# A change to a kernel

A Trainium2 kernel in raw Bass. Each change is traced through the code before it is run; then its result is given, and at the end why.

## The inputs

From the reference program:

~~~python
D_MODEL = 1024
BATCH = 1
SEQ = 256
DEPTH = 1
DEC_BATCH = 8
DEC_SEQ = 4
PAST_LEN = 1024
PAGE_SIZE = 128
MLA_HEADS = 8
MLA_NOPE = 64
MLA_ROPE = 32
MLA_V = 64
Q_LORA = 384
KV_LORA = 256
MLA_SCALE = (MLA_NOPE + MLA_ROPE) ** -0.5
DSA_HEADS = 8
DSA_KV_HEADS = 2
DSA_HEAD_DIM = 64
DSA_SCALE = DSA_HEAD_DIM ** -0.5
IDX_HEADS = 8
IDX_DIM = 64
IDX_ROPE = 32
IDX_TOPK_MAX = 256
IDX_W_SCALE = (IDX_HEADS * IDX_DIM) ** -0.5
REL_BUCKETS = 32
REL_MAX_DIST = 128
PEER_HEADS = 8
PEER_NKEYS = 128
PEER_EXPERTS = PEER_NKEYS * PEER_NKEYS
PEER_QDIM = 256
PEER_HALF = PEER_QDIM // 2
PEER_TOPK = 16
PEER_CHUNK = 256
ROPE_THETA = 10000.0
NORM_EPS = 1e-6
Q_BLOCK = 128
SPLITS = (Q_LORA, KV_LORA, MLA_ROPE, DSA_HEADS * DSA_HEAD_DIM, DSA_KV_HEADS * DSA_HEAD_DIM,
          DSA_KV_HEADS * DSA_HEAD_DIM, IDX_HEADS * IDX_DIM, IDX_DIM, IDX_HEADS)
D_IN = sum(SPLITS)
MIX_WIDTH = MLA_HEADS * MLA_V + DSA_HEADS * DSA_HEAD_DIM
kernel_name = 'hybrid_mla_dsa_peer_step'
~~~

The reference program's inputs, by name, type and shape:

~~~text
x_prompt: float32 [1, 256, 1024]
x_sample: float32 [8, 4, 1024]
cache_ckv: float32 [1, 80, 128, 256]
cache_krope: float32 [1, 80, 128, 32]
cache_k: float32 [1, 80, 128, 2, 64]
cache_v: float32 [1, 80, 128, 2, 64]
cache_kidx: float32 [1, 80, 128, 64]
page_table: int32 [8, 8]
rel_bias: float32 [32, 8]
g_attn: float32 [1, 1024]
w_in: float32 [1, 1024, 2024]
g_q: float32 [1, 384]
w_uq: float32 [1, 384, 768]
g_kv: float32 [1, 256]
w_uk: float32 [1, 256, 8, 64]
w_uv: float32 [1, 256, 8, 64]
w_out: float32 [1, 1024, 1024]
g_ffn: float32 [1, 1024]
w_pq: float32 [1, 1024, 2048]
peer_keys: float32 [1, 8, 2, 128, 128]
peer_u: float32 [1, 16384, 1024]
peer_v: float32 [1, 16384, 1024]
g_final: float32 [1024]
~~~

## The kernel

This version passes the check below. Parts that the changes do not touch are left out, as marked.

~~~python
import math
from contextlib import ExitStack
import numpy as np
import concourse.bass as bass
from concourse import mybir
F32 = mybir.dt.float32
U32 = mybir.dt.uint32
I32 = mybir.dt.int32
ALU = mybir.AluOpType
ACT = mybir.ActivationFunctionType
AX = mybir.AxisListType
DM, SEQ, NB, NT, PAST, PAGE = 1024, 256, 8, 4, 1024, 128
NPG = PAST // PAGE
# ... lines 14 to 25 left out
KEYS, EXPERTS, PTOP = 128, 128 * 128, 16
P = [128, 128, NB * NT]
# ... lines 28 to 32 left out
ZC = [512, 512, 512, DIN - 1536]
# ... lines 34 to 43 left out
SHARED = 4800
NW = 2
CW = 256
RU, RV, RD = 7, 9, 4
PAIR = 2
WIDE = 128 // PAIR
RC = 8 * PAIR
GELU_LAG, SUM_LAG, V_LAG = 3, 6, 5
W_IN, W_PQ, W_HEADS, W_PROMPT, W_INDEX, W_MID = 1, 2, 4, 5, 4, {"m": 4, "d": 2}
GB, GRP, BLK, SUB = 4, 2, 256, 4
STEPS = GRP * SUB
CHOOSE, EARLY = 2, 40
# ... lines 56 to 70 stand in the diff
    U_USE.append(U_PLACE[:n].count(U_PLACE[n]))
N_SLOTS = sum(SLOTS)
V_PLACE = [n % RV for n in range(N_SLOTS)]
V_USE = [n // RV for n in range(N_SLOTS)]
V_LAST = [n - RV for n in range(N_SLOTS)]
END_X, END_GUEST, END_ROW = N_SLOTS - 5, N_SLOTS - 4, N_SLOTS - 1
V_END = {END_X: RU, END_GUEST: RU + 1, END_ROW: U_PLACE[N_SLOTS - 7]}
for i, n in enumerate(V_END):
    V_PLACE[n], V_USE[n] = RV + i, 0
for n in (N_SLOTS - 3, N_SLOTS - 2):
# ... lines 81 to 87 stand in the diff
    ctx = ExitStack()
    with ctx:
        def sb(name, shape, dt=F32):
            return ctx.enter_context(nc.sbuf_tensor(name, shape, dt))
        def sem(name):
            return ctx.enter_context(nc.semaphore(name))
# ... lines 94 to 102 left out
        g_ffn = sb("g_ffn_sb", [128, DM])
        g_fin = sb("g_fin_sb", [128, DM])
# ... lines 105 to 115 left out
        more_u = sb("more_u", [128, DM])
# ... lines 117 to 128 left out
        page_sb = small[0:1, 128:128 + NB * NPG].bitcast(I32)
# ... lines 130 to 142 left out
        kr_2 = sb("kr_2", [128, BLK])
# ... lines 144 to 154 stand in the diff
        qp_t = [qb_t, qn_t]
        shared = sb("shared", [128, SHARED])
        used = [0]
        def carve(base, at, parts, *shape):
            n = int(np.prod(shape))
# ... lines 160 to 211 left out
        sc = region("sc", 128, 4, KEYS)
# ... lines 213 to 235 left out
        junk = [z[:, 0:DM], shared[:, 0:DM], shared[0:32, 2 * DM:3 * DM]]
        x_root = [small[0:128, 5 + t:6 + t] for t in range(3)]
        x_in_sb = [x[0], x[1], shared[0:32, DM:2 * DM]]
# ... lines 239 to 242 left out
        acc = ctx.enter_context(nc.psum_tensor("acc", [128, DM], F32))
        xr_even = ctx.enter_context(nc.psum_tensor("xr_even", [128, DM], F32))
        xr = [xr_even[:, :], xr_odd[:, :]]
# ... lines 246 to 256 left out
        def ready(eng, name):
            n = turn[name]
            eng.wait_ge(bank_full[n % NRING], n // NRING + 1)
            return banks[n % NRING]
        def drained(ins, name):
            ins.then_inc(bank_free[turn[name] % NRING], 1)
        def read_done(eng, name):
            n = turn[name]
            eng.wait_ge(bank_free[n % NRING], n // NRING + 1)
        class Signal:
# ... lines 267 to 269 left out
            def send(self, ins, step):
                self.sent += 1
                assert self.at[step] == self.sent, (self.at, step)
                ins.then_inc(self.sem, self.unit)
            def wait(self, eng, step):
                eng.wait_ge(self.sem, self.at[step] * self.unit)
        tiles = [0, 1, 2]
# ... lines 277 to 287 left out
        x_in = [sem(f"x{t}_in") for t in tiles]
# ... lines 289 to 297 stand in the diff
        kv_in = [sem(f"kv_pages{i}_in") for i in range(4)]
# ... lines 299 to 301 left out
        x_root_ready = Signal("x_root_ready", tiles)
        cq_ready = Signal("cq_ready", tiles)
# ... lines 304 to 316 left out
        wexp_ready = Signal("wexp_ready", [0])
# ... lines 318 to 324 stand in the diff
        first_pair_scored = sem("first_two_heads_of_a_quad_scored")
# ... lines 326 to 328 left out
        chain_v, chain_a = sem("vector_chain"), sem("scalar_chain")
# ... lines 330 to 348 left out
        u_in = [sem(f"u{i}_in") for i in range(RU + 2)]
        v_in = [sem(f"v{i}_in") for i in range(RV + len(V_END))]
        dots_done = sem("dots_done")
        spread_done, sums_done = sem("spread_weights_of_quads_done"), sem("sums_of_quads_done")
        bias_s_in = sem("sample_bias_in")
        y_ready = Signal("y_ready", tiles)
        y_square = Signal("square_sums_of_sample_y_ready", [2])
        handovers = {}
        class Experts:
# ... lines 358 to 383 stand in the diff
        V = nc.vector
# ... lines 385 to 387 left out
        def tr(o, i):
            return T.transpose(o, i, ident[0:i.shape[0], 0:i.shape[0]])
        @block.tensor
        def _(pe):
# ... lines 392 to 409 left out
            def next_tiles_z(c, first, end):
                w, o = lodged(pe, "in", c), acc[:, 512 * (c % 2):512 * (c % 2) + ZC[c]]
                if first == 0 and c > 1:
                    z1_kept_done.wait(pe, c - 2)
                for k in range(first, end):
                    i = mm(o, xt_in[1][:, k, :], w[:, k, 0:ZC[c]], k == 0, k == 7)
                if end == 8:
                    z1_done.send(i, c)
            def z_product_of_sample(c):
                w, b = lodged(pe, "in", c), take(pe, ("z2", c))
                for k in range(8):
                    for q in range(4):
                        m = min(128, ZC[c] - 128 * q)
                        i = mm(b[32 * q:32 * q + 32, 0:m], xt_in[2][:, k, :], w[:, k, 128 * q:128 * q + m], k == 0, k == 7)
                full(i, ("z2", c))
            def sum_slot(t, n):
# ... lines 426 to 428 left out
                if u == BASE[t] // PAIR:
                    if t:
                        y_ready.wait(pe, t - 1)
# ... lines 432 to 452 left out
            experts = Experts("PE", sum_slot, SUM_LAG)
            share = experts.share
            def first_turn(c):
                read_done(pe, ("wo", c, 0))
                b = take(pe, ("x2", 0, c))
# ... lines 458 to 460 left out
                full(i, ("x2", 0, c))
# ... lines 462 to 468 stand in the diff
                    full(i, (what, t, c))
            def chunk_wait(key):
                n = CHUNKS.index(key)
                pe.wait_ge(w_in_slot[place(n)], chunk_count(n))
                return wslots[place(n)]
            def heads_part(t):
# ... lines 475 to 496 left out
                b = take(pe, ("qb", t))
                for r in range(HR):
                    i = tr(b[:, r * n:(r + 1) * n], qb_pairs[0:n, r * 128:(r + 1) * 128])
# ... lines 500 to 507 stand in the diff
                b = take(pe, ("qn", t))
# ... lines 509 to 645 left out
            def sample():
# ... lines 647 to 663 left out
                def transposed(kind, e):
                    if kind == "m":
                        pe.wait_ge(lat_in[e % 3], 32 * (e // 3 + 1) * 2 * GB)
# ... lines 667 to 673 left out
                def logits(kind, e):
                    g, last = e // SUB, e % SUB == SUB - 1
# ... lines 676 to 690 left out
                    else:
                        pe.wait_ge(kv_in[e % 4], 16 * (e // 4 + 1) * 2 * GB)
# ... lines 693 to 708 left out
                def attend(kind, e):
                    last = e % SUB == SUB - 1
# ... lines 711 to 805 left out
            def first_query_product():
                pe.wait_ge(first_pq_in, 32)
                pe.wait_ge(keys_in, 16)
                for h, part in enumerate("ab"):
                    b = take(pe, ("pq", part, 0))
                    for q in range(2):
                        for k in range(8):
                            i = mm(b[:, q * 128:(q + 1) * 128], first_pq[h][:, k, q * 128:(q + 1) * 128], xt[0][:, k, :], k == 0, k == 7)
                    full(i, ("pq", part, 0))
                    next_tiles_z(1, 4 + h, 5 + h)
                    read_done(pe, ("pq", part, 0))
                    b = take(pe, ("sc", part, 0))
                    for q in range(2):
                        i = mm(b[:, q * 128:(q + 1) * 128], qp_t[0][:, 2 * h + q, :], keys_t[:, 2 * h + q, :])
                    full(i, ("sc", part, 0))
            def query_product(c, t):
                n = P[t]
                b = take(pe, ("pq", c, t))
                for half in range(2 if t == 2 else 0):
                    w = chunk_wait((t, "pq", 2 * c + half))
                    for k in range(8):
                        i = blocks_of_sample(b, half, xt[t][:, k, :], w[:, k, :], k)
                    if half == 0:
                        w_even_used.send(i, (t, "pq", 2 * c))
                        share(W_PQ)
                for q in range(4 if t < 2 else 0):
                    w = lodged(pe, "pq", c)[:, q // 2, :, :] if t == 0 else chunk_wait((t, "pq", 2 * c + q // 2))
                    j = q % 2
                    for k in range(8):
                        i = mm(b[:, q * n:(q + 1) * n], w[:, k, j * 128:(j + 1) * 128], xt[t][:, k, 0:n], k == 0, k == 7)
                    if t and q == 1:
                        w_even_used.send(i, (t, "pq", 2 * c))
                        share(W_PQ)
                full(i, ("pq", c, t))
                if t:
                    share(W_PQ)
                read_done(pe, ("pq", c, t))
                if t == 2:
                    b = take(pe, ("pqt", c, t))
                    full(tr(b[:, 0:128], q_pre[c % 2]), ("pqt", c, t))
                    read_done(pe, ("pqt", c, t))
                if t == 2:
                    quad = ("sc", c // 2, t)
                    b = banks[turn[quad] % NRING] if c % 2 else take(pe, quad)
                    for half in range(2):
                        for j in range(2):
                            g = 32 * (2 * (c % 2) + j)
                            i = mm(b[g:g + 32, half * 128:(half + 1) * 128], qp_t[c % 2][:, 2 * j + half, 0:n],
                                   keys_t[:, 4 * c + 2 * j + half, :])
                    if c % 2:
                        full(i, quad)
                    else:
                        i.then_inc(first_pair_scored, 1)
                    return
                b = take(pe, ("sc", c, t))
                for j in range(4):
                    i = mm(b[0:n, j * 128:(j + 1) * 128], qp_t[c % 2][:, j, 0:n], keys_t[:, 4 * c + j, :])
                full(i, ("sc", c, t))
            pe.wait_ge(first_in, FIRST_IN)
            pe.wait_ge(x_in[0], 16)
# ... lines 866 to 868 left out
            for c in range(4):
                z_product(0, c)
                if c in (1, 2):
                    pe.wait_ge(x_in[c], 16)
# ... lines 873 to 878 left out
            for t in tiles:
# ... lines 880 to 890 left out
                if t == 0:
# ... lines 892 to 894 left out
                    next_tiles_z(1, 2, 3)
# ... lines 896 to 929 stand in the diff
                i = mm(b[32 * q:32 * q + 32, 0:1], sel32, small[:, 12:13])
            full(i, ("ysum",))
        @block.scalar
        def _(act):
            def copy(name, o, i, last=True, scale=1.0):
# ... lines 935 to 946 left out
            def keep_z2(c):
                b, last = ready(act, ("z2", c)), ZC[c] - 384
                copy(None, z2_kept[c][0:96, :], b[0:96, 0:128], False, x_root[2][0:96, :])
                copy(("z2", c), z2_kept[c][96:128, 0:last], b[96:128, 0:last], scale=x_root[2][96:128, :])
            def gelu_slot(t, n):
# ... lines 952 to 955 left out
                act.wait_ge(dots_done, n + 1)
# ... lines 957 to 967 left out
            experts = Experts("Activation", gelu_slot, GELU_LAG)
# ... lines 969 to 973 left out
            def y_root(t):
                n = P[t]
                a = small[0:n, 12:13]
                if t == 2:
                    A.activation(small[:, 14:15], eps, ACT.Sqrt)
# ... lines 979 to 985 stand in the diff
                    b = ready(act, ("ysum",))
                    root_ready.send(A.activation(a, b[:, 0:1], ACT.Sqrt, bias=eps, scale=1.0 / DM), ("y", t))
                    return
                link(A, A.activation(junk, acc[0:n, :], ACT.Square, accum_out=a))
                root_ready.send(A.activation(a, a, ACT.Sqrt, bias=eps[0:n, :], scale=1.0 / DM), ("y", t))
            def split(a, m, n):
                return a.rearrange("p (a b) -> p a b", a=m)[:, :, 0:n]
            def x_evac(what, t):
                o = xt[t]
                for c in range(2):
                    b = ready(act, (what, t, c))
                    copy((what, t, c), o[:, 4 * c:4 * c + 4, :], split(b[:, 0:4 * P[t]], 4, P[t]))
# ... lines 998 to 1004 left out
            def heads_part(t):
# ... lines 1006 to 1017 left out
                copy(None, kk_t[:, r0:r0 + n], b[0:QKD, 256:256 + n], False)
# ... lines 1019 to 1027 stand in the diff
                copy(("qn", t), qn_t[:, :, 0:n], split(b[:, 0:4 * n], 4, n))
                for c in range(2):
                    b = ready(act, ("qq", t, c))
                    if t < 2:
                        copy(("qq", t, c), qq_t[:, 4 * c:4 * c + 4, 0:n], split(b[0:QKD, 0:4 * n], 4, n))
# ... lines 1033 to 1050 left out
            def prompt(t):
# ... lines 1052 to 1081 left out
                def values():
                    b = ready(act, ("uv", t))
                    copy(("uv", t), mix_t[t][:, 0:4, :], b[:, :].rearrange("p (a b) -> p a b", b=128))
# ... lines 1085 to 1113 left out
            def sample():
# ... lines 1115 to 1139 left out
                def outputs(kind, e):
                    k = ready(act, (kind + "spt", e))
                    last = e % SUB == SUB - 1
# ... lines 1143 to 1159 left out
                for kind in "md":
# ... lines 1161 to 1163 left out
                    for e in range(STEPS):
# ... lines 1165 to 1176 left out
                        share(W_MID[kind])
                    factors(kind, 1)
# ... lines 1179 to 1185 stand in the diff
                g = gt[:, h:h + m, :]
                act.wait_ge(gate_sub, CHOSEN[t] + p + 1)
                A.activation(g, g, ACT.Exp, scale=1.0 if t else small[:, 4:5]).then_inc(gate_exp, 1)
            def queries(c, t):
                name = ("pq", c, t)
                b = ready(act, name)
                if t == 2:
                    copy(name, q_pre[c % 2], b[:, 0:128])
                    name = ("pqt", c, t)
                    b = ready(act, name)
                if c > 1 and t == 2:
                    if c == 2:
                        act.wait_ge(first_pair_scored, 1)
                    else:
                        ready(act, ("sc", 0, t))
                elif c > 1:
                    ready(act, ("sc", c - 2 if t or c > 2 else "b", t))
                copy(name, qp_t[c % 2][:, :, 0:P[t]], split(b[:, 0:4 * P[t]], 4, P[t]))
# ... lines 1204 to 1218 left out
            for t in tiles:
# ... lines 1220 to 1228 left out
                if t:
                    for c in range(4):
                        share(W_IN)
                if t == 0:
                    act.wait_ge(consts_in, CONSTS_IN)
                    b = ready(act, ("x2", 0, 1))
                    for k in range(4):
# ... lines 1236 to 1258 stand in the diff
                        copy(("pq", part, 0), qp_t[0][:, 2 * h:2 * h + 2, :], split(b[:, 0:256], 2, 128))
                    gate_exps(t, 0)
# ... lines 1261 to 1266 left out
                    for c in range(4):
# ... lines 1268 to 1272 left out
                        if c == 1:
                            queries(3, t)
                        experts.advance(CHOOSE)
# ... lines 1276 to 1286 stand in the diff
                k, j = n % RC, n % PAIR if t < 2 else 0
                u = u_ring[U_PLACE[n]]
                dve.wait_ge(u_in[U_PLACE[n]], (U_USE[n] + 1) * 16)
                V.tensor_tensor_reduce(out=u, in0=u, in1=xr[j], scale=1.0, scalar=0.0,
                                       op0=ALU.mult, op1=ALU.add, accum_out=dots[:, k:k + 1]).then_inc(dots_done, 1)
            def replicate(t, slots):
                if t:
                    dve.wait_ge(dots_done, BASE[t])
# ... lines 1295 to 1301 stand in the diff
            def mean_square(src, width, col, junk):
                n = src.shape[0]
                a = small[0:n, col:col + 1]
                link(V, V.tensor_tensor_reduce(out=junk, in0=src, in1=src, scale=1.0, scalar=0.0, op0=ALU.mult,
                                               op1=ALU.add, accum_out=a))
                return V.tensor_scalar(a, a, 1.0 / width, EPS, ALU.mult, ALU.add)
            def norm(src, gain, o, col):
                a = small[0:src.shape[0], col:col + 1]
                return V.scalar_tensor_tensor(out=o, in0=src, scalar=a, in1=gain, op0=ALU.mult, op1=ALU.mult)
            def rms(src, gain, o, step, sig, t):
                square_ready.send(mean_square(src, DM, 4, o), step)
                root_ready.wait(dve, step)
                a = small[0:src.shape[0], 4:5]
                link(V, V.reciprocal(a, a))
                sig.send(norm(src, gain, o, 4), t)
                sig.wait(dve, t)
# ... lines 1318 to 1328 left out
            def finish(t):
                root_ready.wait(dve, ("y", t))
                a = small[:, 12:13]
# ... lines 1332 to 1342 stand in the diff
                if t == 0:
# ... lines 1344 to 1361 left out
                for r in range(HR):
                    i = V.tensor_copy(free(qb_pairs[0:n, r * 128:r * 128 + 1], (64, 2), (1, 64)),
                                      free(zt[0:n, O_QB + r * HD:O_QB + r * HD + 1], (HR * HD, 2), (1, HD)))
                    if r == HR - 1:
# ... lines 1366 to 1374 stand in the diff
                for i in range(3):
                    share(W_HEADS)
# ... lines 1377 to 1386 left out
            def prompt(t):
# ... lines 1388 to 1390 left out
                first = mask
                for g in range(HG[t]):
                    read_done(dve, ("idx", t, g))
                    for j in range(hp):
# ... lines 1395 to 1397 left out
                        first = iscore[:, 0:nk]
# ... lines 1399 to 1404 left out
                def best(r):
                    src = iwork[:, 0:nk] if r else iscore[:, 0:nk]
# ... lines 1407 to 1459 left out
                for n in range(2 * HG[t] + 1 if t else 0):
# ... lines 1461 to 1471 left out
                    share(W_PROMPT)
            def sample():
                wexp_ready.send(V.tensor_tensor(free(wexp[:, 0, 0:1], (32, NB), (NT, NH), (1, NT)),
                                                free(small[0:32, 16:17], (0, NB), (1, NH), (0, NT)),
                                                free(rep[:, 0, 0:1], (32, NB), (NT, NH), (1, NT)), ALU.mult), 0)
                V.memset(q_idx_s[:, :, :], 0.0)
                V.memset(q_rope_s[:, :, :], 0.0)
                link(V, V.memset(qblk[:, :, :], 0.0))
                for g2 in range(KG):
                    q = slice(g2 * 64, g2 * 64 + 64)
                    V.tensor_scalar(free(qblk[q, 0, g2 * 16:g2 * 16 + 1], (32, NB), (NT, HR), (1, NT)),
                                    free(qb_t[q, 0, 0:1], (NT, NB), (128, HR), (1, NT)), DSA_SCALE, None, ALU.mult)
# ... lines 1484 to 1486 left out
                for q in range(GB):
# ... lines 1488 to 1492 left out
                    drained(V.tensor_scalar(relu_s[g], k[:, :], 0.0, wcol[:, g:g + 1], ALU.max, ALU.mult), ("is", b, g))
# ... lines 1494 to 1576 left out
            def top16(score, work, values, index, last=None):
# ... lines 1578 to 1584 left out
                if last:
                    drained(i, last)
# ... lines 1587 to 1595 left out
            def best_keys(t, h0, m, name):
                n, b = 128, ready(dve, name)
                top16([b[0:n, j * 128:(j + 1) * 128] for j in range(2 * m)], [sc[0:n, j, :] for j in range(2 * m)],
                      [sv[0:n, 2 * h0 + j, :] for j in range(2 * m)], [si_u[0:n, 2 * h0 + j, :] for j in range(2 * m)], name)
            def choose(t, p, pause):
# ... lines 1601 to 1653 left out
            def x_turned(t):
                for c in range(2):
                    b = ready(dve, ("x", t, c))
                    drained(V.tensor_tensor(xt_in[t][:, 4 * c:4 * c + 4, :], b[:, 0:4 * P[t]].rearrange("p (a b) -> p a b", a=4),
                                            free(g_turned[:, 4 * c:4 * c + 1], (1, 4), (0, P[t])), ALU.mult), ("x", t, c))
            dve.wait_ge(first_in, FIRST_IN)
            for t in tiles:
                n = P[t]
                dve.wait_ge(x_in[t], 16)
# ... lines 1663 to 1674 left out
            for t in tiles:
# ... lines 1676 to 1681 left out
                    prompt(t)
# ... lines 1683 to 1689 stand in the diff
                    for q in range(4 if t == 2 else 1):
# ... lines 1691 to 1693 left out
                    drained(i, ("wo", c, t))
                    share(W_IN)
                for c in range(2):
                    read_done(dve, ("wo", c, t))
                if t == 0:
# ... lines 1699 to 1718 stand in the diff
                        dve.wait_ge(z1_out, 16)
                        replicate(0, [1])
                        best_keys(t, 0, 1, ("sc", "a", 0))
                        ready(dve, ("pq", "b", 0))
                        choose(t, 0, lambda: None)
# ... lines 1724 to 1739 stand in the diff
            read_done(pool, ("bias", 2))
# ... lines 1741 to 1748 left out
            def fetch_v(n):
# ... lines 1750 to 1754 left out
                if n == END_X:
                    pool.wait_ge(sums_done, BASE[2] // PAIR + 1)
                elif n in V_END:
                    pool.wait_ge(dots_done, max(m for m in range(N_SLOTS) if U_PLACE[m] == V_END[n]) + 1)
                elif n >= RV:
                    pool.wait_ge(sums_done, V_LAST[n] // PAIR + 1)
# ... lines 1761 to 1764 left out
            for t in tiles:
                for j in range(SLOTS[t]):
# ... lines 1767 to 1769 left out
                    if n in (2, 6):
                        ready(pool, ("pq", {2: 1, 6: 2}[n], 0))
                    if n == U_GUESTS[0][0]:
# ... lines 1773 to 1778 stand in the diff
                        out=u_ring[U_PLACE[n]], out_offset=None, in_=inp["peer_u"],
                        in_offset=bass.IndirectOffsetOnAxis(ap=eid[t][:, j:j + 1], axis=0)).then_inc(u_in[U_PLACE[n]], 16)
                    if n >= V_LAG:
                        fetch_v(n - V_LAG)
            for n in range(BASE[2] + SLOTS[2] - V_LAG, BASE[2] + SLOTS[2]):
                fetch_v(n)
        @block.sync
        def _(sp):
            def load(o, i, s):
                sp.dma_start(o, i).then_inc(s, 16)
            def bcast(src, n):
                return bass.AP(src.tensor, src.offset, [[0, 128], [1, n]])
            sp.dma_start(x[0][:, :], inp["x_prompt"][0, 0:128, :]).then_inc(x_in[0], 16)
# ... lines 1792 to 1809 left out
            def chunk(n):
                t, w, c = CHUNKS[n]
                load(wslots[place(n)].rearrange("p k c -> p (k c)"), inp["w_" + w][c, :, :], w_in_slot[place(n)])
            def chunk_used(n):
                t, w, c = CHUNKS[n]
                if c % 2 == 0:
                    w_even_used.wait(sp, CHUNKS[n])
# ... lines 1817 to 1831 stand in the diff
                for name, src in (("ckv", ckv_nat[0:n, t, :]), ("kr", kk[0:n, IDX:QKD]), ("k", zt[0:n, O_KB:O_KB + 128]),
                                  ("v", zt[0:n, O_VB:O_VB + 128]), ("ki", kk[0:n, 0:IDX])):
                    o = out[name + "_p"][t * 128:(t + 1) * 128, :] if t < 2 else out[name + "_s"]
                    sp.dma_start(o, src).then_inc(stored_z, 16)
            def page(table, pg, o, arrived):
                sp.dma_start(o, table[bass.ds(pg, 1), :, :].rearrange("a p c -> p (a c)")).then_inc(arrived, 16)
            def page_id(at):
                return sp.value_load(page_sb[0:1, at], min_val=0, max_val=inp["cache_kv"].shape[0] - 1)
# ... lines 1840 to 1852 left out
            def step_pages(kind, e, ids=None):
                for q in range(GB):
                    for p in range(2):
                        pg = ids[2 * q + p] if ids else page_of[q * NPG + e % SUB * 2 + p]
                        if kind == "m":
                            page(inp["cache_ckv"], pg, nat_c[e % 3][:, q, p, :], lat_in[e % 3])
                            page(inp["cache_krope"], pg, kr_t[e % 3][32 * q:32 * q + 32, p * PAGE:(p + 1) * PAGE], lat_in[e % 3])
                        else:
                            page(inp["cache_kv"], pg, nat_c[(3, 2, 0, 1)[e % 4]][:, q, p, :], kv_in[e % 4])
# ... lines 1862 to 1870 stand in the diff
            lodge_columns("in", 1)
            load(x[1][:, :], inp["x_prompt"][0, 128:256, :], x_in[1])
            load(x_in_sb[2], inp["x_sample"].rearrange("b t d -> (b t) d"), x_in[2])
# ... lines 1874 to 1913 left out
            ready(sp, ("pq", 3, 0))
            chunks(1, "out", 0, 2)
            store_rows(1)
            ready(sp, ("uv", 1))
# ... lines 1918 to 1936 stand in the diff
                sp.dma_start(bias_s[h * NT:(h + 1) * NT, 0:PAST + NT],
# ... lines 1938 to 1941 left out
            for e in range(SUB, STEPS):
# ... lines 1943 to 1948 stand in the diff
                    sp.wait_ge(stored_z, 240)
                    sp.wait_ge(queries_ready, 1)
                elif e < 4:
                    ready(sp, ("mso", STEPS - 4 + e))
                else:
                    ready(sp, ("dso", e - 4))
                step_pages("d", e, ids)
            for c in range(3):
# ... lines 1957 to 1963 stand in the diff
                     bass.AP(inp["g_final"].tensor, inp["g_final"].offset + 256 * q, [[0, 32], [1, 256]]), g_fin_in)
            output(2)
            sp.wait_ge(y_out, 16 * 6)
            sp.wait_ge(stored_z, 240)
def shape_constants():
# ... lines 1969 to 1984 left out
    qb, qt, gr = q // 32, q % NT, np.arange(GRP)
# ... lines 1986 to 2037 left out
def kernel(**inputs):
# ... lines 2039 to 2041 left out
    arrays, inp, cst, out = {}, {}, {}, {}
    laid = laid_out(inputs)
    for name in INPUTS:
        a = np.ascontiguousarray(laid[name])
        arrays[f"in_{name}"] = a
        inp[name] = nc.dram_tensor(f"in_{name}", a.shape, mybir.dt.from_np(a.dtype), kind="ExternalInput").ap()
    inp["peer_u"], inp["peer_v"] = (inp[n].rearrange("l e d -> (l e) d") for n in ("peer_u", "peer_v"))
    for name, a in shape_constants().items():
        arrays[f"const_{name}"] = a
        cst[name] = nc.dram_tensor(f"const_{name}", a.shape, F32, kind="ExternalInput").ap()
    for name, shape in OUTPUTS.items():
# ... lines 2053 to 2061 left out
~~~

## The check

Each version is built for the chip and then run in the instruction-level simulator with its race detector on. The run must end, and the outputs must be finite and agree with the reference within bounds. A version can fail by a data race, a semaphore race, a deadlock, NaN or inf, wrong values, a read of memory that it has not written, or a refusal by the build. The simulator fills memory that was never written with NaN and refuses most reads of bytes that still belong to an earlier tile.

## Change 1, to the kernel above

~~~diff
--- before.py
+++ after.py
@@ -56,15 +56,17 @@
 PRELOADED = 4
 SLOTS = [128, 128, 32]
 BASE = [sum(SLOTS[:t]) for t in range(3)]
-FRONT = 5 * W_IN + 4 * W_HEADS + 8 * W_PQ + 16 * CHOOSE
-SHARES = [16 * CHOOSE, FRONT + 12 + 9 * W_PROMPT, FRONT - 8 * CHOOSE + 3 * W_INDEX + 2 * STEPS * sum(W_MID.values())]
+FRONT = 5 * W_IN + 4 * W_HEADS
+SHARES = [16 * CHOOSE, FRONT + 12 + 9 * W_PROMPT, FRONT + 3 * W_INDEX + 2 * STEPS * sum(W_MID.values()),
+          8 * W_PQ + 16 * CHOOSE, 8 * W_PQ + 8 * CHOOSE]
 PARTS = [[(0, 1), (1, 1), (2, 2), (4, 2), (6, 2)], [(2 * c, 2) for c in range(4)], [(0, 1), (1, 1)]]
 STARTS = [[16 * h for h, _ in p] for p in PARTS]
 CHOSEN = [sum(len(p) for p in PARTS[:t]) for t in range(3)]
-U_GUESTS = [(24, 118), (144, sum(SLOTS) - 1)]
+KEPT_FROM, KEPT_TO = 50, 138
+U_GUESTS = [(24, 84), (144, sum(SLOTS) - 1)]
 U_PLACE, U_LAST, U_USE = [], [], []
 for n in range(sum(SLOTS)):
-    places = [*range(RU), *(RU + i for i, (a, b) in enumerate(U_GUESTS) if a <= n <= b)]
+    places = [*(p for p in range(RU) if p != 1 or not KEPT_FROM <= n < KEPT_TO), *(RU + i for i, (a, b) in enumerate(U_GUESTS) if a <= n <= b)]
     last = {p: max([m for m in range(n) if U_PLACE[m] == p], default=-1) for p in places}
     U_PLACE.append(min(places, key=lambda p: (last[p], p)))
     U_LAST.append(last[U_PLACE[n]])
@@ -81,7 +83,9 @@
     V_LAST[n] = n - RV - 2
     V_PLACE[n], V_USE[n] = V_LAST[n] % RV, V_LAST[n] // RV + 1
 STAIR = 16 + 15 * 8
-FIRST_SLOT = [0, EARLY, 128, 256]
+FIRST_SLOT = [0, EARLY, 66, 114, 128, 144]
+U_AGAIN = min(n for n in range(KEPT_TO, N_SLOTS) if U_PLACE[n] == 1)
+U_KEPT = max(n for n in range(KEPT_FROM) if U_PLACE[n] == 1)
 def free(ap, *dims):
     return bass.AP(ap.tensor, ap.offset, [list(ap.ap[0])] + [list(d) for d in dims])
 def build(nc, inp, cst, out, scr_b, scr_d, scr_s, scr_z1, scr_z2):
@@ -144,11 +148,11 @@
         xt_f = sb("xt", [128, 1024])
         xt = [xt_f[:, 0:8 * P[t]].rearrange("p (k n) -> p k n", k=8) for t in range(3)]
         mix_f = sb("mix_t", [128, 1024])
-        xn2 = mix_f
         mix_t = [mix_f[:, 0:8 * P[t]].rearrange("p (k n) -> p k n", k=8) for t in range(3)]
         ql_f = sb("ql_t", [128, 2048])
         ql_t = ql_f[:, :].rearrange("p (c h n) -> p c h n", c=2, h=NH)
         qq_t = sb("qq_t", [QKD, NH, 128])
+        xn2 = [mix_f, more_u, qq_t[0:32, :, :].rearrange("p h n -> p (h n)")]
         qn_t = sb("qn_t", [128, HR, 128])
         qb_t = sb("qb_t", [128, HR, 128])
         cq_t = qn_t[:, 0:3, :]
@@ -289,9 +293,10 @@
         y_out = sem("y_stored")
         w_in_slot = [sem(f"w_slot{i}_in") for i in range(4)]
         wslots = [f.rearrange("p (k c) -> p k c", k=8) for f in (wflat[:, 0:2048], wflat[:, 2048:4096], zflat[:, :], ql_f[:, :])]
+        yn = mix_f
         PLACES = {(1, "out"): (0, 1, 2, 3), (1, "pq"): (0, 1, 2, 0, 1, 2, 0, 1),
                   (2, "out"): (0, 1, 2, 3), (2, "pq"): (0, 1, 2, 0, 1, 2, 0, 1)}
-        CHUNKS = [(t, w, c) for t in (1, 2) for w, n in (("out", 4), ("pq", 8)) for c in range(n)]
+        CHUNKS = [(t, w, c) for w, n in (("out", 4), ("pq", 8)) for t in (1, 2) for c in range(n)]
         page_ids_in = sem("page_ids_in")
         idx_in = [sem(f"index_pages{b}_in") for b in range(2)]
         lat_in = [sem(f"latent_pages{i}_in") for i in range(3)]
@@ -318,7 +323,7 @@
         sel_ready = Signal("sel_ready", tiles)
         w_even_used = Signal("w_even_used", [c for c in CHUNKS if c[2] % 2 == 0])
         xn2_ready = Signal("xn2_ready", tiles)
-        ROOTS = [("x", 0), ("x", 1), ("x", 2), ("z", 0), ("h", 0), ("z", 1), ("h", 1), ("z", 2), ("y", 0), ("h", 2), ("y", 1),
+        ROOTS = [("x", 0), ("x", 1), ("x", 2), ("z", 0), ("h", 0), ("z", 1), ("h", 1), ("z", 2), ("h", 2), ("y", 0), ("y", 1),
                  ("y", 2)]
         square_ready = Signal("mean_square_ready", [r for r in ROOTS if r[0] != "y"])
         root_ready = Signal("root_ready", ROOTS)
@@ -358,26 +363,24 @@
             def __init__(self, name, slot, lag):
                 self.slot, self.lag, self.done, self.n = slot, lag, 0, 0
                 self.log = handovers[name] = []
-            def front(self, t):
-                self.t, self.weight = t, 0
+            def front(self, stage):
+                self.stage, self.weight = stage, 0
             def share(self, w):
-                if self.t:
+                if self.stage:
                     self.advance(w)
+            def due(self):
+                first, end = FIRST_SLOT[self.stage:self.stage + 2]
+                return first + (end - first) * self.weight // SHARES[self.stage]
             def advance(self, w):
                 self.weight += w
-                self.log.append((self.t, w))
-                assert self.weight <= SHARES[self.t], (self.t, self.weight)
-                first, end = FIRST_SLOT[self.t:self.t + 2]
-                until = first + (end - first) * self.weight // SHARES[self.t] - self.lag
+                self.log.append((self.stage, w))
+                assert self.weight <= SHARES[self.stage], (self.stage, self.weight)
+                self.rest(self.due() - self.lag)
+            def closer(self, lag):
+                self.rest(self.due() - lag)
+            def rest(self, until):
                 while self.n < until:
-                    self.slot(max(self.t - 1, 0), self.n)
-                    self.n += 1
-            def closer(self, lag):
-                first, end = FIRST_SLOT[self.t:self.t + 2]
-                self.rest(self.t - 1, first + (end - first) * self.weight // SHARES[self.t] - lag - BASE[self.t - 1])
-            def rest(self, t, slots=None):
-                while self.n < BASE[t] + (slots or SLOTS[t]):
-                    self.slot(t, self.n)
+                    self.slot(max(t for t in tiles if BASE[t] <= self.n), self.n)
                     self.n += 1
         block = ctx.enter_context(nc.Block())
         T = nc.tensor
@@ -462,7 +465,7 @@
             def transpose_x(t, what):
                 for c in range(2):
                     b = take(pe, (what, t, c))
-                    src = x_in_sb[t] if what == "x" else xn2
+                    src = x_in_sb[t] if what == "x" else xn2[t]
                     for j in range(4):
                         k = 4 * c + j
                         i = tr(b[:, j * P[t]:(j + 1) * P[t]], src[0:P[t], k * 128:(k + 1) * 128])
@@ -500,8 +503,6 @@
                 full(i, ("qb", t))
                 share(W_HEADS)
                 share(W_HEADS)
-                if t == 2:
-                    experts.rest(1, 4)
                 if t == 0:
                     next_tiles_z(0, 1, 3)
                 qrope_ready.wait(pe, t)
@@ -896,34 +897,36 @@
                     first_turn(0)
                     next_tiles_z(1, 3, 4)
                     read_done(pe, ("x2", 0, 0))
-                else:
-                    experts.closer(4)
-                    xn2_ready.wait(pe, t)
-                    transpose_x(t, "x2")
-                    share(W_IN)
-                read_done(pe, ("x2", t, 1))
-                for c in range(4):
-                    if t == 0 and c == 0:
-                        first_query_product()
-                        next_tiles_z(1, 6, 8)
-                        for q in (2, 3):
-                            z_product_of_sample(q)
-                    else:
-                        query_product(c, t)
-                    if t == 1 or t == 2 and c % 2:
-                        for i in range(4):
-                            share(CHOOSE)
-                    elif t == 0 and c == 2:
-                        next_tiles_z(2, 0, 8)
-                        next_tiles_z(3, 0, 8)
-                        for i in range(6):
-                            experts.advance(CHOOSE)
-                if t == 0:
+                    read_done(pe, ("x2", 0, 1))
+                    first_query_product()
+                    next_tiles_z(1, 6, 8)
+                    for q in (2, 3):
+                        z_product_of_sample(q)
+                    for c in range(1, 4):
+                        query_product(c, 0)
+                        if c == 2:
+                            next_tiles_z(2, 0, 8)
+                            next_tiles_z(3, 0, 8)
+                            for i in range(6):
+                                experts.advance(CHOOSE)
                     for i in range(10):
                         experts.advance(CHOOSE)
                 else:
-                    experts.rest(t - 1)
-            experts.rest(2)
+                    share(W_IN)
+            for t in (1, 2):
+                experts.front(t + 2)
+                experts.closer(4)
+                xn2_ready.wait(pe, t)
+                transpose_x(t, "x2")
+                read_done(pe, ("x2", t, 1))
+                for c in range(4):
+                    query_product(c, t)
+                    if t == 1 or c % 2:
+                        for i in range(4):
+                            share(CHOOSE)
+                if t == 1:
+                    experts.rest(BASE[1])
+            experts.rest(N_SLOTS)
             y_square.wait(pe, 2)
             b = take(pe, ("ysum",))
             for q in range(4):
@@ -979,7 +982,7 @@
                 act.wait_ge(sums_done, (BASE[t] + SLOTS[t]) // PAIR)
                 if t:
                     y_ready.wait(act, t - 1)
-                junk = shared[0:n, 2560:2560 + DM] if t else xn2[0:n, :]
+                junk = shared[0:n, 2560:2560 + DM]
                 if t == 2:
                     a = small[:, 12:13]
                     y_square.send(A.activation(shared[:, 2560:2816], acc[:, 0:256], ACT.Square, accum_out=a), 2)
@@ -1019,9 +1022,6 @@
                 copy(("kv", t), kb_t[:, r0:r0 + n], b[:, 384:384 + n])
                 b = ready(act, ("qb", t))
                 copy(("qb", t), qb_t[:, :, 0:n], split(b[:, 0:4 * n], 4, n))
-                if t == 2:
-                    y_root(0)
-                    experts.rest(1, 4)
                 share(W_HEADS)
                 share(W_HEADS)
                 b = ready(act, ("qn", t))
@@ -1179,7 +1179,6 @@
                     folded(kind, 1)
                     if kind == "m":
                         k = ready(act, ("uv", 2))
-                        act.wait_ge(y_out, 16)
                         copy(("uv", 2), mix_t[2][:, 0:4, :], split(k[:, 0:128], 4, 32))
             def gate_exps(t, p):
                 h, m = PARTS[t][p]
@@ -1236,23 +1235,7 @@
                         copy(("x2", 0, 1), xt[0][:, 4 + k, :], b[:, 128 * k:128 * k + 128], k == 3, g_ffn_turned[:, 4 + k:5 + k])
                 root(("h", t))
                 if t:
-                    x_evac("x2", t)
-                if t:
                     share(W_IN)
-                    for c in range(4):
-                        share(W_PQ)
-                        queries(c, t)
-                        share(W_PQ)
-                        if t == 2 and c % 2 == 0:
-                            continue
-                        share(CHOOSE)
-                        share(CHOOSE)
-                        gate_exps(t, c // t)
-                        share(CHOOSE)
-                        share(CHOOSE)
-                    experts.rest(t - 1)
-                    if t == 2:
-                        y_root(1)
                 else:
                     for h, part in enumerate("ab"):
                         b = ready(act, ("pq", part, 0))
@@ -1276,11 +1259,31 @@
                         experts.advance(CHOOSE)
                         if c == 0:
                             keep_z1(3)
-            experts.rest(2)
+            for t in (1, 2):
+                experts.front(t + 2)
+                x_evac("x2", t)
+                for c in range(4):
+                    share(W_PQ)
+                    queries(c, t)
+                    share(W_PQ)
+                    if t == 2 and c % 2 == 0:
+                        continue
+                    share(CHOOSE)
+                    share(CHOOSE)
+                    gate_exps(t, c // t)
+                    share(CHOOSE)
+                    share(CHOOSE)
+                if t == 1:
+                    experts.rest(BASE[1])
+                    y_root(0)
+                    experts.rest(BASE[1] + 4)
+            experts.rest(BASE[2])
+            y_root(1)
+            experts.rest(N_SLOTS)
             y_root(2)
             y_ready.wait(act, 2)
             for q in (2, 3):
-                act.dma_start(out["y_s"][:, 256 * q:256 * q + 256], xn2[32 * q:32 * q + 32, 0:256]).then_inc(y_out, 16)
+                act.dma_start(out["y_s"][:, 256 * q:256 * q + 256], yn[32 * q:32 * q + 32, 0:256]).then_inc(y_out, 16)
         @block.vector
         def _(dve):
             def dot_slot(t, n):
@@ -1295,7 +1298,7 @@
                 m = WIDE if t < 2 else 32
                 for j in slots:
                     for q in range(128 // m):
-                        i = V.tensor_copy(xr[j][m * q:m * q + m, :], xn2[m * j:m * j + m, :])
+                        i = V.tensor_copy(xr[j][m * q:m * q + m, :], xn2[t][m * j:m * j + m, :])
                 link(V, i)
             experts = Experts("DVE", dot_slot, 0)
             share = experts.share
@@ -1332,11 +1335,13 @@
                 link(V, V.reciprocal(a, a))
                 if t == 0:
                     dve.wait_ge(g_fin_in, 16)
+                if t == 1:
+                    dve.wait_ge(y_out, 16)
                 if t == 2:
                     dve.wait_ge(g_fin_in, 16 * 5)
                     dve.wait_ge(y_out, 32)
                 w = DM if t < 2 else 256
-                y_ready.send(norm(acc[:, 0:w], g_fin[:, 0:w], xn2[:, 0:w], 12), t)
+                y_ready.send(norm(acc[:, 0:w], g_fin[:, 0:w], yn[:, 0:w], 12), t)
                 y_ready.wait(dve, t)
             def post(t):
                 n, zt = P[t], zs[t]
@@ -1366,9 +1371,6 @@
                         post_ready.send(i, t)
                 link(V, rope(t, zt[0:n, O_QI:O_QI + 1], NH, IDX, qq[0:n, 0, 0:1], QKD))
                 link(V, V.tensor_copy(qq[0:n, :, 32:IDX], free(zt[0:n, O_QI + 32:O_QI + 33], (IDX, NH), (1, 32))))
-                if t == 2:
-                    finish(0)
-                    experts.rest(1, 10)
                 share(W_HEADS)
                 read_done(dve, ("q", t, 1))
                 qrope_ready.send(rope(t, q_rope[0:n, 0:1], NH, ROPE, qq[0:n, 0, IDX:IDX + 1], QKD), t)
@@ -1683,7 +1685,6 @@
                 else:
                     sample()
                     dve.wait_ge(x_in[2], 32)
-                    dve.wait_ge(y_out, 16)
                 for c in (0, 1) if t else (1, 0):
                     share(W_IN)
                     b = ready(dve, ("wo", c, t))
@@ -1699,20 +1700,12 @@
                     b = ready(dve, ("x2", 0, 0))
                     drained(V.tensor_tensor(xt[0][:, 0:4, :], b[:, :].rearrange("p (a b) -> p a b", a=4),
                                             free(g_ffn_turned[:, 0:1], (1, 4), (0, 128)), ALU.mult), ("x2", 0, 0))
-                rms(x[t][0:n, :], g_ffn[0:n, :], xn2[0:n, :], ("h", t), xn2_ready, t)
+                if t == 1:
+                    dve.wait_ge(dots_done, U_KEPT + 1)
+                rms(x[t][0:n, :], g_ffn[0:n, :], xn2[t][0:n, :], ("h", t), xn2_ready, t)
                 share(W_IN)
-                for c in range(4):
-                    share(W_PQ)
-                    share(W_PQ)
-                    if t == 2 and c % 2 == 0:
-                        continue
-                    if t == 2:
-                        best_keys(t, c // 2, 1, ("sc", c // 2, t))
-                        choose(t, c // 2, lambda: share(CHOOSE))
-                    elif t == 1:
-                        best_keys(t, 2 * c, 2, ("sc", c, t))
-                        choose(t, c, lambda: share(CHOOSE))
-                    elif c:
+                for c in range(0 if t else 4):
+                    if c:
                         best_keys(t, 2 * c, 2, ("sc", c, t))
                         choose(t, c + 1, lambda: experts.advance(CHOOSE))
                     else:
@@ -1724,16 +1717,31 @@
                         replicate(0, [0])
                         best_keys(t, 1, 1, ("sc", "b", 0))
                         choose(t, 1, lambda: experts.advance(CHOOSE))
-                if t:
-                    experts.rest(t - 1)
-                    replicate(t, range(PAIR if t < 2 else 1))
-                    experts.rest(t, 6)
-                    if t == 2:
-                        finish(1)
-            experts.rest(2)
+            for t in (1, 2):
+                experts.front(t + 2)
+                for c in range(4):
+                    share(W_PQ)
+                    share(W_PQ)
+                    if t == 1:
+                        best_keys(t, 2 * c, 2, ("sc", c, t))
+                        choose(t, c, lambda: share(CHOOSE))
+                    elif c % 2:
+                        best_keys(t, c // 2, 1, ("sc", c // 2, t))
+                        choose(t, c // 2, lambda: share(CHOOSE))
+                if t == 1:
+                    experts.rest(BASE[1])
+                    replicate(1, range(PAIR))
+                    experts.rest(BASE[1] + 6)
+                    finish(0)
+                    experts.rest(BASE[1] + 10)
+            experts.rest(BASE[2])
+            replicate(2, [0])
+            experts.rest(BASE[2] + 6)
+            finish(1)
+            experts.rest(N_SLOTS)
             finish(2)
             assert handovers["PE"] == handovers["Activation"] == handovers["DVE"]
-            for t in (1, 2):
+            for t in range(1, len(SHARES)):
                 assert sum(w for u, w in handovers["DVE"] if u == t) == SHARES[t], (t, sum(w for u, w in handovers["DVE"] if u == t))
         @block.gpsimd
         def _(pool):
@@ -1773,6 +1781,8 @@
                         pool.wait_ge(sums_done, 1)
                     if n == U_GUESTS[1][0]:
                         pool.wait_ge(sums_done, BASE[1] // PAIR + 1)
+                    if n == U_AGAIN:
+                        pool.wait_ge(dots_done, BASE[1] + 1)
                     if U_LAST[n] >= 0:
                         pool.wait_ge(dots_done, U_LAST[n] + 1)
                     nc.gpsimd.indirect_dma_start(
@@ -1817,15 +1827,12 @@
                 else:
                     ready(sp, ({"out": "wo", "pq": "pq"}[w], c // 2, t))
             page_of = []
-            def chunks(t, w, first, last, ids=0):
+            def chunks(t, w, first, last):
                 for c in range(first, last):
                     n = CHUNKS.index((t, w, c))
                     if w == "pq":
                         chunk_used([m for m in range(n) if place(m) == place(n)][-1])
                     chunk(n)
-                    for i in range(len(page_of), len(page_of) + ids):
-                        page_of.append(sp.value_load(page_sb[0:1, i:i + 1], min_val=0,
-                                                     max_val=inp["cache_kv"].shape[0] - 1))
             def store_rows(t):
                 n, zt = P[t], zs[t]
                 post_ready.wait(sp, t)
@@ -1862,9 +1869,9 @@
             def output(t):
                 y_ready.wait(sp, t)
                 if t < 2:
-                    sp.dma_start(out["y_p"][t * 128:(t + 1) * 128, :], xn2[:, :]).then_inc(y_out, 16)
+                    sp.dma_start(out["y_p"][t * 128:(t + 1) * 128, :], yn[:, :]).then_inc(y_out, 16)
                 for q in range(0 if t < 2 else 2):
-                    sp.dma_start(out["y_s"][:, 256 * q:256 * q + 256], xn2[32 * q:32 * q + 32, 0:256]).then_inc(y_out, 16)
+                    sp.dma_start(out["y_s"][:, 256 * q:256 * q + 256], yn[32 * q:32 * q + 32, 0:256]).then_inc(y_out, 16)
             load(relb, inp["rel_bias"], hot_in)
             load(hot_u, cst["hot"], hot_in)
             lodge_columns("in", 0)
@@ -1918,19 +1925,14 @@
             sp.wait_ge(stored_z, 160)
             chunks(1, "out", 2, 4)
             sp.wait_ge(page_ids_in, 16)
-            chunks(1, "pq", 0, 3, PRELOADED)
+            page_of.extend(page_id(slice(i, i + 1)) for i in range(GB * NPG))
             logits_sb.wait(sp, ("d", 1, HG[1] - 1))
             sp.wait_ge(z2_out, 16 * 16)
             sp.dma_start(zs[2], scr_z2).then_inc(z_in, 16)
-            chunks(1, "pq", 3, 8, PRELOADED)
-            ready(sp, ("pq", 2, 1))
+            ready(sp, ("wo", 1, 1))
             index_pages(0)
-            ready(sp, ("pq", 3, 1))
             index_pages(1)
             step_pages("m", 0)
-            output(0)
-            sp.wait_ge(dots_done, U_GUESTS[0][1] + 1)
-            load(x[2][0:P[2], :], inp["x_sample"].rearrange("b t d -> (b t) d"), x_in[2])
             store_rows(2)
             sp.wait_ge(scr_s_out, 16)
             for h in range(NH):
@@ -1943,6 +1945,8 @@
                 ids = step_ids(e)
                 ready(sp, ("mso", e - 3))
                 step_pages("m", e, ids)
+            sp.wait_ge(dots_done, U_GUESTS[0][1] + 1)
+            load(x[2][0:P[2], :], inp["x_sample"].rearrange("b t d -> (b t) d"), x_in[2])
             for e in range(STEPS):
                 ids = step_ids(e) if e >= SUB else None
                 if e == 0:
@@ -1957,7 +1961,9 @@
                 ready(sp, ("dso", STEPS - 3 + c))
                 chunks(2, "out", c, c + 1)
             chunks(2, "out", 3, 4)
+            chunks(1, "pq", 0, 8)
             chunks(2, "pq", 0, 8)
+            output(0)
             output(1)
             for q in range(4):
                 load(g_fin[32 * q:32 * q + 32, 0:256],
~~~

### Trace

1. Hunks in order.
- Constants: `SHARES` gets five stages, guest 0 ends at slot 84, and place 1 is withheld for slots 50..137.
- `FIRST_SLOT` is [0,40,66,114,128,144]; `U_AGAIN` and `U_KEPT` are new.
- `xn2` becomes three buffers: `mix_f`, `more_u`, `qq_t[0:32]`.
- `yn = mix_f`; `CHUNKS` goes out1, out2, pq1, pq2; `ROOTS` has ("h",2) before ("y",0).
- `Experts` counts by stage.
- PE, Activation and DVE: queries and choices of tiles 1 and 2 move behind the sample; `finish(0)`/`y_root(0)` move after slot 128; several `y_out` waits go.
- Pool: a wait at `U_AGAIN`.
- SP: page ids, index pages, x_sample load, chunks and `output(0)` are reordered.

2. U places by hand. Slots 0..23 take n%7. From 24 the cycle is 7,3,4,5,6,0,1,2, so place 1 is used at 30, 38, 46 and `U_KEPT`=46. From 50 the cycle is 4,5,6,0,2,7,3; place 7 is last used at 83. From 85 it is 4,5,6,0,2,3, ending with 137 at place 2. Slot 138 takes place 1, so `U_AGAIN`=138; 144 takes 8, then 2,1,3,4,5,6,0 and round. Could `END_ROW` meet `END_GUEST` in one place? `U_PLACE[281]`: 137%8=1, place 2, while `END_GUEST` has 8. They are distinct.

3. `more_u` as `xn2[1]`. The `u_ring` list is left out; the wait only makes sense if place 1 is `more_u`, which cannot be confirmed. On that footing the write follows `dve.wait_ge(dots_done, U_KEPT + 1)`, 47. At the end of stage 1 DVE has issued about 65 dots, so the wait is met. No gather goes to place 1 for 50..137. The last reader is `replicate(1, range(PAIR))`; slot 128's dot follows it on DVE, and Pool waits `dots_done >= BASE[1] + 1` = 129 before gather 138. PE's transposes precede the scores that choose(1) consumed. Ordered at both ends.

4. `xn2[2]`: QKD = 96, so `qq_t[0:32]` is 32 partitions by 8*128 = 1024 columns, the needed shape. The printed Activation copy into `qq_t` is under `t < 2`. DVE writes it after the sample and its output product. `replicate(2, [0])` copies 32 partitions at a time to starts 0, 32, 64, 96, the form already in use. No printed line touches `qq_t` in between.

5. `yn` in `mix_f`. The removed waits on `y_out` guarded an early output of tile 0. Now `finish(0)` writes `mix_f` after `experts.rest(BASE[1])`, hence after tile 2's `wo` product was read. `finish(1)` waits 16 and `finish(2)` waits 32; SP's and Activation's stores total 1+1+2+2 = 6, matching `y_out, 16 * 6`. Each next writer has its wait.

6. Weights. FRONT = 5+16 = 21. Stage 2: 21+12+96 = 129. Stage 3: PE gives 2 shares of `W_PQ` per c and 4 of `CHOOSE`, so 16+32 = 48, equal to `SHARES[3]`. Stage 4 has choices only at c = 1, 3: 16+16 = 32, equal to `SHARES[4]`. Activation gives the same order; DVE's choice calls its pause inside unseen lines, with the same count per choice as before. The logs agree.

7. Does SP stall on `dots_done` >= 85 before the d pages? DVE needs 48*w/129 >= 19, so w of 52. Before the sample's steps it has 16+12 = 28, and the m steps add 64. All m pages are issued before the wait, so DVE reaches w = 52 within the m steps. Place 7's last dot is slot 83, covered by 85. Then x_sample arrives and `x_in[2], 32` on DVE is met.

8. The turn at slot 128. DVE runs `rest(134)`, then `finish(0)` waits for ("y",0). Activation runs `rest(128)`, then `y_root(0)` waits for sums_done 64. PE's `rest(BASE[1])` needs v127, which Pool fetches after u132; that needs dots 126 (cycle of six) and choose(1), both done. PE's sum of slot 128 waits for y_ready 0, but PE's due passes 134 only in stage 4, and DVE's `finish(0)` does not depend on that sum. Activation's `rest(132)` needs dots 132, and DVE gave 134. No cycle.

9. Stage 4: `rest(138)` on DVE needs u137, hence v131, hence sums up to slot 122; done. u144 waits sums_done 65, i.e. slots 128 and 129. PE reaches them once due is 136, and needs v129, fetched after u134. DVE's stage ends at dot 143, which does not need u144. It closes too. At slot 256 the chain is the analogous one: 262 dots need u261, v255 and sums up to 246.

10. Fewer U places in the sample: a PE sum at due D reaches D-6, needs v D-7, u D-2, dots D-8; DVE stands at D. With `closer(4)` it needs dots D-6. Activation at lag 3 covers both.

11. Weight slots. SP loads in `CHUNKS` order. (1,pq,0) waits on the previous holder of place 0, (2,out,0), through `w_even_used`; PE sends out1, out2, pq1, pq2 in that order. (2,pq,7) waits on (2,pq,4), which PE sends in `query_product(2, 2)`; that happens without `output(0)`, since DVE's need for `y_out` 16 comes only in `finish(1)`. No deadlock. `index_pages` now follow `ready(sp, ("wo", 1, 1))`: the out1 product has ended, and it is the last reader of the slots then. Where index and latent buffers lie is in unseen lines.

12. `y_root(0)` now uses `shared[.., 2560:3584]` as junk. Does a choice use `sc` there at that moment? DVE has ended choose(1) (its dots 127 come after) and enters choose(2) only after `finish(0)`, which waits for the root. No overlap with choice scratch. The same columns were junk for tile 1 while tile-2 gates and ids were live.

13. Is tile 1's gate lost when choose(2) runs while slots of tile 1 are pending? `gate_exps` works on `gt[:, h:h + m, :]` without t. In the prior schedule choose(1,3) rewrote heads 6, 7 with due about 40+88*118/126 = 122, slots 122..127 of those heads still pending. If Activation's weights came straight from `gt` that would already conflict, so a separate copy is likely; the deciding lines are left out, and this stays the main risk.

14. `qp_t` is `[qb_t, qn_t]`; queries of tile 1 now overwrite them after the sample. DVE's read for `qblk` and PE's reads precede the output product, hence `xn2_ready`, hence this copy. `ROOTS` matches Activation's calls: z2, h2, y0, y1, y2. Page ids: 32 loads, as 4 per chunk times 8 before; `page_of` index tops out at 31.

15. Weighing: no printed line yields a fault. The riskiest new access is `more_u` as `xn2[1]`, closed by `dots_done` 47 before and 129 after. Unseen are the gate storage and the overlays of page buffers, where a race or wrong values would arise. The forecast is a pass.

Verdict before the run: it passes the check (chance of passing: 74 in 100).

### Result

The version failed with a data race.

~~~text
RaceCondition: Single-core race (core 0)
READ(qb_t) without proper synchronization with prior op WRITE(qb_t) which is Activation instruction #309, but this READ is only synchronized with Activation instructions through #305.
Prior Instruction I-3796 : ACT Activation wait:S[bank3_full]>=28 out=[dt.float32@qb_t_set:[[512, 128], [128, 4], [1, 32]]] in=[dt.float32@bank3_set:[[512, 128], [1, 128]], 0, 1, 0] func=ActivationFunctionType.Copy  update:S[bank3_free]++1
Current Instruction I-6051 : DVE TensorScalarPtr wait:S[vector_chain]>=195 out=[dt.float32@xt_set+512:[[1024, 64], [32, 8], [1, 16]]] in=[dt.float32@qb_t_set:[[512, 64], [4, 8], [128, 4], [1, 4]], 0.125] op0=AluOpType.mult reverse0=False op1=AluOpType.bypass reverse1=False apply_transpose=False is_tensor_scalar_addr=False is_scalar_tensor_tensor=False is_tensor_tensor_scan=False negate_second_output=False 
~~~

## Trying a fix

DVE instruction I-6051 reads `qb_t` with factor 0.125 and writes `xt_set+512`: it is the `qblk` build in DVE's `sample()`. The unordered writer is I-3796, Activation #309, which drains bank 3 into 32 columns of each of the four blocks of `qb_t`: `copy(("qb", t), ...)` for t = 2. DVE is ordered only behind #305. In the kernel before the change, Activation ran `y_root(0)` right after that copy, and DVE waited for its root in `finish(0)` inside `post(2)`. That wait also covered the copy. The change moved both calls behind slot 128 and left nothing in their place. The first line of `sample()` is the place for the repair: a wait for the drain of `("qb", 2)`, the message's `bank3_free` increment. It precedes the memsets and every `qblk` part, and restores the lost order without an early output. The later writes of `qb_t` in `queries` already follow `root(("h", 2))`; no other printed read shows this slip.

~~~diff
--- before.py
+++ after.py
@@ -1474,4 +1474,5 @@
                     share(W_PROMPT)
             def sample():
+                read_done(dve, ("qb", 2))
                 wexp_ready.send(V.tensor_tensor(free(wexp[:, 0, 0:1], (32, NB), (NT, NH), (1, NT)),
                                                 free(small[0:32, 16:17], (0, NB), (1, NH), (0, NT)),
~~~

`read_done` waits for the increment that the copy itself carries, so DVE's read follows #309. PE's and Activation's way to the copy needs nothing from DVE's `sample()`, and DVE has already issued its shares of the heads, so no cycle should arise. A later increment of that bank needs PE to take it again after this drain. The risk is another order lost with `finish(0)` or `output(0)`, in page buffers or gate storage on left-out lines. Chance of passing: 72 in 100.

The patched version passed the check.

The run confirms that one wait closes the race; the patched version was not run on a chip. The patch cures the fault and keeps the whole change. It stands earlier than the race needs, since `wexp` and the three memsets do not touch `qb_t`; directly before the loop of `V.tensor_scalar` would do. "The change moved both calls behind slot 128" is false: `y_root(0)` follows `experts.rest(BASE[1])`, so it precedes slot 128.

## Why change 1 failed

Rule: engines run independently and only semaphores order them (the Trainium skill, the architecture page); the missing edge comes from the code. Before the change the read was protected only by the side order of the root of tile 0, a wait meant for another buffer. A chip could therefore give `qblk` old `qb_t` contents; whether its timing would do so is not run.

The trace in hindsight. Step 14 stopped short; its sentence is true but covers only half of the question: "DVE's read for `qblk` and PE's reads precede the output product, hence `xn2_ready`, hence this copy." It ordered that read only against the later overwrite through `qp_t`, and never asked who writes `qb_t` before it. Step 1 listed the move of `finish(0)`/`y_root(0)`, but its "after slot 128" is false for `y_root(0)`, which stands just before slot 128; `finish(0)` stands after slot 133. Yet step 8 tested only the new place, for deadlock, and step 5 looked only at `mix_f` and its `y_out` waits.

The printed diff showed the loss. The removed Activation lines stand right under the `("qb", t)` copy. The removed DVE lines stand in `post`, before `sample()`, and `finish` opens with `root_ready.wait`. The printed read follows `link(V, V.memset(qblk[:, :, :], 0.0))`, which orders DVE only with itself.

Step 15 was false in saying that no printed line yields a fault, and its forecast of a pass was wrong; it looked for a race only in unseen places, while this one lay on printed lines. Step 13's gate worry was left open as a risk; the patched version passed, so no run shows a fault there. The slot counts of step 2, the share counts of step 6 and the roots of step 14 recount correctly.

To carry over. When a change moves a call that holds a cross-engine wait, take the instructions queued before the matching send and check that each later conflicting access, on the waiting engine or on one ordered behind it, is still ordered after them, directly or through another engine, whatever buffer the call itself was about.
